# A change to a kernel

A Trainium2 kernel in raw Bass. Each change is traced through the code before it is run; then its result is given, and at the end why.

## The inputs

From the reference program:

~~~python
D_MODEL = 1024
BATCH = 1
SEQ = 256
DEPTH = 1
HEAD_DIM = 64
SB_HEADS = 8
MB_HEADS = 8
SB_WIDTH = SB_HEADS * HEAD_DIM
MB_WIDTH = MB_HEADS * HEAD_DIM
SB_QBLOCK = 128
MB_BLOCK = 256
MB_TOPK = 3
MB_QCHUNK = 64
REL_BUCKETS = 32
REL_MAX_DIST = 128
IN_WIDTH = 3 * SB_WIDTH + 3 * MB_WIDTH + 2 * D_MODEL
N_EXPERTS = 64
N_GROUPS = 8
TOPK_GROUPS = 4
TOPK_EXPERTS = 8
EXPERT_FF = 256
SHARED_FF = 256
ROUTED_SCALE = 2.5
MOE_ROW_BLOCK = 256
N_MOD = 6
EPS = 1e-6
NEG = -1e30
D_CONV = D_MODEL
CONV_WIDTH = 3
MLA_HEADS = 8
QK_NOPE = 128
QK_ROPE = 64
V_HEAD = 128
Q_LORA = 256
KV_LORA = 128
ROPE_THETA = 10000.0
Q_BLOCK = 128
MEM_LEN = 256
MEM_HEADS = 4
MEM_HEAD_DIM = D_MODEL // MEM_HEADS
N_EXPERTS_2 = 16
EXPERT_FF_2 = 1024
CAPACITY_FACTOR = 2
IN_COLS = 3 * D_CONV + Q_LORA + KV_LORA + QK_ROPE + 2 * D_MODEL
_drawn_inputs = setup_inputs
def setup_inputs(seed=0):
    out = dict(first_inputs(seed))
    for name, value in second_inputs(seed + 1).items():
        if name != "x":
            out[name + "_2"] = value
    return out
def setup_inputs(seed=0):
    import zlib
    import numpy as np
    out = dict(_drawn_inputs(seed))
    spreads = {}
    factors = {'norm_mix_g_2': 2.917,
     'conv_b_2': 4.249,
     'q_norm_g_2': 8.0,
     'kv_norm_g_2': 8.0,
     'b_gate_2': 8.0,
     'norm_mem_g_2': 8.0,
     'norm_memkv_g_2': 8.0,
     'norm_moe_g_2': 10.209,
     'norm_final_g_2': 8.031}
    for name, (base, spread) in spreads.items():
        noise = np.random.default_rng([zlib.crc32(name.encode()), seed]).standard_normal(out[name].shape)
        drawn = base * np.exp(spread * noise) if base else spread * noise
        out[name] = __import__('jax').numpy.asarray(drawn.astype(out[name].dtype))
    for name, factor in factors.items():
        out[name] = (out[name] * factor).astype(out[name].dtype)
    return out
~~~

## The kernel

This version passes the check below. Parts that the changes do not touch are left out, as marked.

~~~python
import math
from contextlib import ExitStack
import numpy as np
import concourse.bass as bass
from concourse import mybir
F32 = mybir.dt.float32
F32R = mybir.dt.float32r
I32 = mybir.dt.int32
ALU = mybir.AluOpType
ACT = mybir.ActivationFunctionType
AX = mybir.AxisListType.X
P = 128
D = 1024
KT = D // P
T = 256
TT = T // P
EPS = 1e-6
NEG = -1e30
HEADS = 8
HD = 64
E1, FF1, SLOTS1 = 64, 256, 64
GROUPS, TOPK = 8, 8
PAIRS_PER_TURN = 2
TURNS1 = E1 // (2 * PAIRS_PER_TURN)
EXTRA = T * TOPK // SLOTS1
ITEMS = E1 + EXTRA + 4
FAR = 1.0e6
E2, FF2, CAP2 = 16, 1024, 32
TURNS2 = E2 // 4
MLA_NOPE, MLA_ROPE, MLA_V = 128, 64, 128
QL, KVL = 256, 128
MEMH = 4
RING, SLOT = 6, 4096
BANKS = 7
PAD = 383
VEC = {}
for _name, _rows in (("c", 8), ("b_ada", 48), ("norm1_g", 8), ("norm2_g", 8), ("final_g", 8), ("norm_mix_g_2", 8),
                     ("norm_mem_g_2", 8), ("norm_memkv_g_2", 8), ("norm_moe_g_2", 8), ("norm_final_g_2", 8)):
    VEC[_name] = (sum(n for _, n in VEC.values()), _rows)
VEC2 = {}
for _name, _rows in (("b_gate_2", 16), ("conv_w_2", 24), ("conv_b_2", 8), ("q_norm_g_2", 2), ("kv_norm_g_2", 1),
                     ("rel_bias", 8)):
    VEC2[_name] = (sum(n for _, n in VEC2.values()), _rows)
C_ID, C_BEFORE, C_ONES, C_BEFORE2, C_AFTER, C_IOTA, C_SEL, C_PIDX = 0, 128, 256, 384, 512, 640, 768, 769
C_WIDTH = 770
R_COS, R_SIN, R_PERM, R_WIDTH = 0, 256, 512, 640
# ... lines 47 to 50 left out
    before = (r[:, None] < r[None, :]).astype(np.float32)
# ... lines 52 to 58 left out
    half = MLA_ROPE // 2
# ... lines 60 to 75 left out
ADA_FIRST, ADA = 4, 12
IN_A = {}
START = "aakaakkk"
CHUNKS_A = [("w_ada" if _x == "a" else "w_mem_kv_2", 512 * START[:_i].count(_x), 512, 8) for _i, _x in enumerate(START)]
# ... lines 80 to 85 left out
CHUNKS_B = [("w_in_2", 3072, 512, 8), ("w_in_2", 0, 512, 8), ("w_in_2", 512, 512, 8), ("w_uq_2", 0, 1536, 2), ("w_ukv_2", 0, 2048, 1)]
# ... lines 87 to 89 left out
WHOLE = ("w_ada", "shared_gu", "w_down_sh", "w_uq_2", "w_ukv_2")
def slots_of(chunks, base):
    at, m = [], base
    for c in chunks:
        at.append(m)
        m += 1 if c[0] in WHOLE else 2
    return at, m
SLOT_A, NA = slots_of(CHUNKS_A, 0)
SLOT_B, NAB = slots_of(CHUNKS_B, NA)
NB = NAB - NA
SPLIT = [("a", n) for n, c in enumerate(CHUNKS_A) if c[0] not in WHOLE] + \
        [("b", n) for n, c in enumerate(CHUNKS_B) if c[0] not in WHOLE]
SPLIT_AT = {x: k for k, x in enumerate(SPLIT)}
JOBS = ["vec"] + [f"memT{j}" for j in range(4)] + [f"xT{j}" for j in range(4)] + ["ms0", "ms1"]
# ... lines 104 to 116 left out
JOBS += [f"hN{j}" for j in range(4)] + ["shg", "shu", "rank1", "count1", "start1", "tabT", "item", "eidx"]
JOBS += ["ms3", "ms4", "cq", "ckv"] + [f"xc{j}" for j in range(2)] + ["msq"] + [f"xc{j}" for j in range(2, 4)]
JOBS += [f"qn{j}" for j in range(4)] + [f"qr{j}" for j in range(2)] + [f"kn{j}" for j in range(4)] + \
        [f"v{j}" for j in range(4)] + [f"rot{j}" for j in range(3)]
# ... lines 121 to 126 left out
        JOBS += [f"fill{2 * _s + 1}"]
    if _s >= 2:
        JOBS += [f"lo{_s - 2}"]
JOBS += [f"conv{j}" for j in range(4)] + [f"mla{j}" for j in range(4)] + ["mix0", "mix1", "mix2", "ms5", "mix3"]
JOBS += [f"mq{j}" for j in range(4)]
for _s in range(MEMH + 1):
    if _s < MEMH:
        JOBS += [f"mS{_s}"]
    if _s >= 1:
        JOBS += [f"mP{_s - 1}", f"mO{_s - 1}"]
JOBS += ["mo0", "mo1", "mo2", "ms6", "mo3", "route2"] + [f"gN{j}" for j in range(4)]
JOBS += ["affT", "selT", "rank2"]
JOBS2 = ["ms7"] + [f"oN{j}" for j in range(4)]
AT, _next = {}, 0
for _name in JOBS + JOBS2:
    if _name == "ms3" and _next % BANKS == 3:
        _next += 1
    AT[_name] = (_next % BANKS, sum(b == _next % BANKS for b, _ in AT.values()))
    _next += 1
assert len(AT) == len(JOBS) + len(JOBS2)
def last_uses(names):
    return list({AT[n][0]: n for n in names}.values())
def build(nc, a, out):
    ctx = ExitStack()
    with ctx:
        def sb(name, shape, dt=F32):
            return ctx.enter_context(nc.sbuf_tensor(name, shape, dt))
        def sem(name):
            return ctx.enter_context(nc.semaphore(name))
# ... lines 156 to 160 left out
        NBUF, BUF = 13, KT * T
# ... lines 162 to 169 left out
        small = sb("small", [P, 192])
        rbias = sb("router_bias_rows", [P, E1])
        tab_i = sb("item_table", [1, 64], I32)
        psum = ctx.enter_context(nc.psum_tensor("psum", [P, 8, 512], F32))
        bias_dram = nc.dram_tensor("bias_rows", (HEADS, P, PAD), F32, kind="Internal").ap()
        def buf(i, n=BUF, off=0):
            return arena[:, i * BUF + off:i * BUF + off + n]
        def buf_r(i, n=BUF, off=0):
            return arena_r[:, i * BUF + off:i * BUF + off + n]
        def tiles(i, n=KT):
            return buf(i, n * T).rearrange("p (k t) -> p k t", t=T)
        ident = cst[:, C_ID:C_ID + P]
        before = cst[:, C_BEFORE:C_BEFORE + P]
        after = cst[:, C_AFTER:C_AFTER + P]
        ones = cst[:, C_ONES:C_ONES + P]
        mask3 = cst[:, C_BEFORE:C_BEFORE + 3 * P]
        iota = cst[:, C_IOTA:C_IOTA + P]
        xT, hT = tiles(0), tiles(1)
        QK = tiles(2, 16)
        V1 = buf(4).rearrange("p (t f) -> p t f", t=TT)
        G1 = tiles(5, 16)
        OT = tiles(7)
# ... lines 192 to 195 left out
        sq, sq_g = [tiles(8), tiles(9)], tiles(7)
# ... lines 197 to 213 left out
        rstd_lo = buf(8, 2 * T, 1024)
        def rstd_of(n):
            return buf(8, T, (n % 2) * T)
        gs = small[:, 8:24]
# ... lines 218 to 247 left out
        at_p = [buf(10, 512, 0), buf(10, 512, 512)]
        at_pT = [buf(10, 512, 1024), buf(10, 512, 1536)]
        mx2 = small[:, 24:28].rearrange("p (i t) -> p i t", i=2)
        sm2 = small[:, 28:32].rearrange("p (i t) -> p i t", i=2)
        mqT, moT = tiles(8), tiles(9)
        wr2 = buf(5, KT * E2).rearrange("p (k e) -> p k e", k=KT)
        yn = tiles(4)
        rt2 = rt[:, 0:TT * E2].rearrange("p (t e) -> p t e", t=TT)
        sel2 = rt[:, 64:64 + TT * E2]
        sil2 = buf(6, 256, 1024)
        aT2 = [buf(4, 256, 256 * e).rearrange("p (k c) -> p k c", c=CAP2) for e in range(4)]
        zeros = buf(4, P, 1024)
        def tiles_r(i):
            return buf_r(i).rearrange("p (k t) -> p k t", t=T)
        PARTS = {"mem": (tiles_r(7), tiles_r(10)), "h1": (tiles_r(0), tiles_r(1)), "O": (tiles_r(8), tiles_r(7)),
                 "merged": (tiles_r(9), tiles_r(2)), "h4": (tiles_r(2), tiles_r(1)), "conv": (tiles_r(2), tiles_r(5)),
                 "mla": (tiles_r(1), tiles_r(6)), "yn": (tiles_r(2), tiles_r(4)), "h5": (tiles_r(2), tiles_r(1)),
                 "mo": (tiles_r(3), tiles_r(9))}
        WHOLE_X = {"mem": memT, "h1": hT, "O": OT, "merged": merged, "h4": hT, "conv": gbT, "mla": oT, "yn": yn, "h5": hT, "mo": moT}
        PART_AT = {x: i for i, x in enumerate(PARTS)}
        def vcol(name, k):
            table, off = (VEC, 0) if name in VEC else (VEC2, P)
            return vec[:, off + table[name][0] + k:off + table[name][0] + k + 1]
        def vcols(name):
            table, off = (VEC, 0) if name in VEC else (VEC2, P)
            return vec[:, off + table[name][0]:off + table[name][0] + table[name][1]]
        rows_in, x_in, mem_in, cst_in = sem("vector_rows_arrived"), sem("x_arrived"), sem("mem_arrived"), sem("constants_arrived")
        bias_out, bias_in = sem("bias_rows_written"), sem("bias_table_arrived")
        wr1_in, rope_in, wr2_in = sem("router1_arrived"), sem("rope_arrived"), sem("router2_arrived")
        out_done = sem("output_written")
        load_a = [sem(f"ring_slot{i}_loaded_a") for i in range(RING)]
        load_b = [sem(f"ring_slot{i}_loaded_b") for i in range(RING)]
        used_a, used_b = sem("chunks_used_a"), sem("chunks_used_b")
        bank_full = [sem(f"bank{i}_full") for i in range(BANKS)]
        bank_free = [sem(f"bank{i}_free") for i in range(BANKS)]
        squares_ready, mean_ready, rstd_ready, normed = (sem(n) for n in ("squares_ready", "mean_ready", "rstd_ready", "normed"))
        dve_step, act_step = sem("dve_step"), sem("act_step")
        rows_zeroed, csil_ready, cs32_ready, mod_full, mod_ready = (
            sem(n) for n in ("rows_zeroed", "c_silu_ready", "c_silu_wide_ready", "mod_columns_full", "mod_ready"))
        relb_ready, bias_staged = sem("rel_bias_wide_ready"), sem("bias_staged")
        sb_abs, sb_soft, sb_rest, sb_arg, sb_exp, sb_a = (
            sem(n) for n in ("sb_abs_ready", "sb_softplus_ready", "sb_log_rest_ready", "sb_log_a_ready", "sb_exp_ready", "sb_a_ready"))
        at_max, at_exp, at_p_ready = sem("softmax_max_ready"), sem("softmax_exp_ready"), sem("softmax_p_ready")
        gates_exp, gates_ready = sem("gates_exp_ready"), sem("gates_ready")
        merged_ready, x_ready = sem("merged_ready"), sem("residual_ready")
        act_func = sem("act_value_ready")
        w_high, w_low = sem("weights_high_ready"), sem("weights_low_ready")
        x_high, x_low = sem("activation_high_ready"), sem("activation_low_ready")
        again_in = sem("x_arrived_again")
        sh_ready, route_ready = sem("shared_hidden_ready"), sem("routing_step_ready")
        table_ready = sem("item_table_ready")
        hn_high = sem("h_rows_high_ready")
        y_high0, y_high1, y_copied = sem("y0_high_ready"), sem("y1_high_ready"), sem("y_split")
        p_ready, gathered, g_copied = sem("onehot_ready"), sem("gathered"), sem("gather_copied")
        gu_copied, turned, sil_ready, aT_ready = sem("gu_copied"), sem("gu_transposed"), sem("silu_ready"), sem("hidden_ready")
        y0_done, pT_done, pT_copied, scattered = (sem(n) for n in ("y0_done", "onehot_transposed", "onehot_copied", "scattered"))
        acc_ready, acc_read = sem("accumulators_ready"), sem("accumulators_read")
        act_squares = sem("squares_by_scalar_ready")
        q_scaled, rope_done, conv_ready = sem("low_rank_normed"), sem("rotated"), sem("convolved")
        p2_ready, gathered2, g2_copied, pwT2_done, pwT2_copied, gu2_copied, turned2, sil2_ready, aT2_ready, y20_copied, y21_copied, scattered2 = (
            sem(n + "_moe2") for n in ("onehot_ready", "gathered", "gather_copied", "weights_transposed", "weights_copied", "gu_copied",
                                       "gu_transposed", "silu_ready", "hidden_ready", "y0_copied", "y1_copied", "scattered"))
        block = ctx.enter_context(nc.Block())
        def bank(name):
            return psum[:, AT[name][0], :]
        def full(eng, name):
            eng.wait_ge(bank_full[AT[name][0]], AT[name][1] + 1)
            return bank(name)
        def evacuated(eng, name):
            eng.wait_ge(bank_free[AT[name][0]], AT[name][1] + 1)
        def frees(ins, name):
            ins.then_inc(bank_free[AT[name][0]], 1)
        def where(chunk_id):
            part, n = chunk_id
            chunks, at, base, loads = (CHUNKS_A, SLOT_A, 0, load_a) if part == "a" else (CHUNKS_B, SLOT_B, NA, load_b)
            s = at[n] % RING
            return s, loads[s], 16 * sum(pieces(chunks[m]) for m in range(n + 1) if at[m] % RING == s)
        def pieces(spec):
            return 2 if spec[0] == "shared_gu" or spec[:3] == ("w_in_2", 3072, 512) else 1
        def split_views(k, q):
            s = where(SPLIT[k])[0]
            c = slice(q * SLOT // 4, (q + 1) * SLOT // 4)
            return ring[:, s, c], ring_r[:, s, c], ring_r[:, (s + 1) % RING, c]
        @block.sync
        def _(sp):
# ... lines 333 to 389 left out
                    s = (NA + NB + c) % RING
                    sp.wait_ge(used_b, i * 24 + (NB + c - RING + 1))
                    if c < 16:
                        dst = ring[:, s, :].rearrange("p (g k) -> p g k", g=2)
                        for g, w in enumerate(("w_exp_gate_2", "w_exp_up_2")):
                            src = a[w][0, i * 4 + c // 4].rearrange("(p k) f -> p (k f)", p=P)
                            sp.dma_start(dst[:, g], src[:, (c % 4) * 2 * FF2:((c % 4) + 1) * 2 * FF2]).then_inc(load_b[s], 16)
                    else:
                        dst = ring[:, s, :].rearrange("p (e f) -> p e f", e=4)
                        for j in range(4):
                            sp.dma_start(dst[:, j], a["w_exp_down_2"][0, i * 4 + j, (c - 16) * P:(c - 15) * P, :])\
                              .then_inc(load_b[s], 16)
            for j in range(2):
                evacuated(sp, f"oN{2 * j + 1}")
                sp.dma_start(out[0, j * P:(j + 1) * P, :], buf(6, D, j * D)).then_inc(out_done, 16)
            sp.wait_ge(out_done, 32)
        def arrived(eng, chunk_id):
            _, done, value = where(chunk_id)
            eng.wait_ge(done, value)
        def arrived_moe1(eng, i, c):
            s = (NA + c) % RING
            base = sum(pieces(CHUNKS_A[m]) for m in range(len(CHUNKS_A)) if SLOT_A[m] % RING == s)
            eng.wait_ge(load_a[s], i * 32 + 16 * (base + 2))
        def arrived_moe2(eng, i, c):
            s = (NA + NB + c) % RING
            base = sum(pieces(CHUNKS_B[m]) for m in range(len(CHUNKS_B)) if SLOT_B[m] % RING == s)
            parts = [2] * 16 + [4] * 8
            mine = [m for m in range(24) if (NA + NB + m) % RING == s]
            eng.wait_ge(load_b[s], i * (16 * sum(parts[m] for m in mine)) + 16 * (base + sum(parts[m] for m in mine if m <= c)))
        @block.gpsimd
        def _(pool):
            pool.dma_start(cst[:, :], a["cst"]).then_inc(cst_in, 16)
            pool.dma_start(rbias[:, :], a["router_bias"][0:1, :].to_broadcast([P, E1])).then_inc(cst_in, 16)
            pool.dma_start(onehot[0:32, :], a["buckets"]).then_inc(cst_in, 16)
            pool.wait_ge(bias_staged, 2 * HEADS)
            pool.dma_start(bias_dram.rearrange("h p c -> p h c"), bias_st).then_inc(bias_out, 16)
            pool.wait_ge(bias_out, 16)
            skew = bass.AP(bias_dram.tensor, P - 1, [[PAD - 1, P], [P * PAD, HEADS], [1, T]])
            pool.dma_start(biasT, skew).then_inc(bias_in, 16)
            evacuated(pool, "av7")
            pool.dma_start(xN, a["x"][0].rearrange("(t p) f -> p t f", p=P)).then_inc(again_in, 16)
            pool.wait_ge(at_exp, HEADS)
            pool.dma_start(wr1, a["w_router"][0].rearrange("(k p) e -> p k e", p=P)).then_inc(wr1_in, 16)
            evacuated(pool, "route1")
            pool.dma_start(rope, a["rope"]).then_inc(rope_in, 16)
            pool.wait_ge(x_low, 2 * PART_AT["yn"] + 2)
            evacuated(pool, "mix0")
            pool.dma_start(wr2, a["w_router_2"][0].rearrange("(k p) e -> p k e", p=P)).then_inc(wr2_in, 16)
        @block.scalar
        def _(act):
            A = nc.scalar.activation
            def copy_out(name, dst, src=None):
                src = full(act, name) if src is None else src
                frees(A(dst, src, ACT.Copy), name)
            turns_a = [None]
            def high(k, quarters=range(4)):
                if k >= len(SPLIT):
                    return
                for q in quarters:
# ... lines 449 to 459 left out
                    whole, _, hi = split_views(k, q)
                    A(hi, whole, ACT.Copy).then_inc(w_high, 1)
            def x_high_part(name, half):
                k = slice(4 * half, 4 * half + 4)
                A(PARTS[name][0][:, k, :], WHOLE_X[name][:, k, :], ACT.Copy).then_inc(x_high, 1)
            def normed_high(name, n):
                for half in range(2):
                    act.wait_ge(normed, 2 * n + half + 1)
                    x_high_part(name, half)
            act.wait_ge(rows_zeroed, 1)
# ... lines 470 to 484 left out
            for dst, nm in ((memT, "memT"), (xT, "xT")):
                for j in range(4):
                    copy_out(f"{nm}{j}", dst[:, 2 * j:2 * j + 2, :], full(act, f"{nm}{j}").rearrange("p (k t) -> p k t", t=T))
            def rms_act(n):
                act.wait_ge(mean_ready, n + 1)
                A(rstd_of(n), rstd_of(n), ACT.Ln).then_inc(act_step, 1)
                act.wait_ge(act_step, n + 1)
                A(rstd_of(n), rstd_of(n), ACT.Exp, scale=-0.5).then_inc(rstd_ready, 1)
            rms_act(0)
            rms_act(1)
            def ada_copy(n):
                if n >= 2:
                    act.wait_ge(mod_full, n - 1)
                copy_out(f"ada{n}", ada_rows[n % 2])
# ... lines 499 to 533 left out
            for s in range(HEADS + 2):
                high(11 + s // 2, (2 * (s % 2), 2 * (s % 2) + 1))
                if s < HEADS:
                    ps = full(act, f"z{s}")
                    if s >= 1:
                        act.wait_ge(sb_rest, s)
                    A(sc_L, ps[:, 0:W3], ACT.Abs, scale=HD ** -0.5).then_inc(sb_abs, 1)
                    act.wait_ge(sb_abs, 3 * s + 1)
                    A(sc_L, sc_L, ACT.Exp, scale=-1.0).then_inc(sb_abs, 1)
                    act.wait_ge(sb_abs, 3 * s + 2)
                    act.wait_ge(cst_in, 48)
                    A(sc_L, sc_L, ACT.Ln, bias=ones[:, 0:1]).then_inc(sb_abs, 1)
                    act.wait_ge(at_max, s + 1)
                    A(sc_p[s % 2][:, 0:P], sc_p[s % 2][:, 0:P], ACT.Exp, bias=mx1[:, s % 2, 0:1],
# ... lines 548 to 554 left out
                if 1 <= s <= HEADS:
                    h = s - 1
                    act.wait_ge(sb_arg, s)
                    A(sc_a[h % 2], sc_a[h % 2], ACT.Exp).then_inc(sb_exp, 1)
                    copy_out(f"pT{h}", sc_pT[h % 2], full(act, f"pT{h}")[:, 0:W3])
                if s >= 2:
# ... lines 561 to 570 left out
            for q in (0, 2, 1, 3):
                A(G1[:, 4 * q:4 * q + 4, :], G1[:, 4 * q:4 * q + 4, :], ACT.Sigmoid).then_inc(gates_ready, 1)
            for half in range(2):
                act.wait_ge(merged_ready, 2 * half + 2)
# ... lines 575 to 581 left out
            for k in range(KT):
                if k % 4 == 0:
                    act.wait_ge(normed, 4 + k // 4 + 1)
                A(hT[:, k, :], hT[:, k, :], ACT.Identity, bias=mod[:, 24 + k:25 + k]).then_inc(act_func, 1)
            act.wait_ge(route_ready, 1)
            A(rt[:, 0:P], rt[:, 0:P], ACT.Exp, scale=-1.0).then_inc(act_func, 1)
            for j in range(4):
                nm = f"hN{j}"
# ... lines 590 to 592 left out
                dst = hN_hi[:, t, :].rearrange("p (k c) -> p c k", k=KT)[:, 64 * half:64 * half + 64, :]
                A(dst, full(act, nm).rearrange("p (c k) -> p c k", k=KT), ACT.Copy).then_inc(hn_high, 1)
            frees(A(shg_s, full(act, "shg").rearrange("p (k t) -> p k t", t=T), ACT.Silu), "shg")
            act.wait_ge(table_ready, 1)
# ... lines 597 to 599 left out
            with act.Fori(0, turns1) as i:
                for j in range(PAIRS_PER_TURN):
                    act.wait_ge(used_a, i * 6 + (NA + 3 * j + 2))
                    A(gu_s, psum[:, 5, :], ACT.Copy).then_inc(gu_copied, 1)
                    act.wait_ge(turned, i * 2 + (j + 1))
                    act.wait_ge(aT_ready, i * 2 + (j + 1))
                    A(sil1, psum[:, 6, 0:256], ACT.Silu).then_inc(sil_ready, 1)
                    act.wait_ge(pT_copied, i * 2 + (j + 1))
                    act.wait_ge(y0_done, i * 2 + (j + 1))
                    A(y_hi[:, 0:512], psum[:, 4, :], ACT.Copy, scale=wslot[:, j:j + 1]).then_inc(y_high0, 1)
                    act.wait_ge(used_a, i * 6 + (NA + 3 * j + 3))
                    A(y_hi[:, 512:D], psum[:, 7, :], ACT.Copy, scale=wslot[:, j:j + 1]).then_inc(y_high1, 1)
            kb = SPLIT_AT[("b", 0)]
            for j in range(4):
                act.wait_ge(acc_read, j + 1)
                A(sq[1][:, 2 * j:2 * j + 2, :], xT[:, 2 * j:2 * j + 2, :], ACT.Square).then_inc(act_squares, 1)
            high(kb)
            rms_act(3)
# ... lines 618 to 625 left out
            act.wait_ge(q_scaled, 1)
            A(rstd_lo, rstd_lo, ACT.Ln).then_inc(act_func, 1)
            act.wait_ge(act_func, 10)
            A(rstd_lo, rstd_lo, ACT.Exp, scale=-0.5).then_inc(act_func, 1)
            for j in range(2, 4):
                copy_out(f"xc{j}", xcT[:, 2 * j:2 * j + 2, :], full(act, f"xc{j}").rearrange("p (k t) -> p k t", t=T))
# ... lines 632 to 680 left out
            for g in (g_conv, g_mla):
                for half in range(2):
                    A(g[:, 4 * half:4 * half + 4, :], g[:, 4 * half:4 * half + 4, :], ACT.Sigmoid).then_inc(gates_ready, 1)
            high(kb + 13)
            high(kb + 14)
# ... lines 686 to 714 left out
            for t in range(TT):
                ins = A(rt2[:, t, :], bank("route2")[:, t * E2:(t + 1) * E2], ACT.Exp, bias=mx2[:, 0, t:t + 1],
                        accum_out=sm2[:, 0, t:t + 1])
            frees(ins, "route2")
            for j in range(4):
                nm = f"gN{j}"
                t, half = j // 2, j % 2
                dst = hN[:, t, :].rearrange("p (k c) -> p c k", k=KT)[:, 64 * half:64 * half + 64, :]
                frees(A(dst, full(act, nm).rearrange("p (c k) -> p c k", k=KT), ACT.Copy), nm)
            act.sem_inc(y20_copied, 1)
            with act.Fori(0, TURNS2) as i:
                for e in range(4):
                    act.wait_ge(used_b, i * 24 + (NB + 4 * e + 4))
                    A(gu_s, psum[:, 5 + 2 * (e % 2), :], ACT.Copy).then_inc(gu2_copied, 1)
                    act.wait_ge(turned2, i * 4 + (e + 1))
                    act.wait_ge(aT2_ready, i * 4 + (e + 1))
                    A(sil2.rearrange("p (f c) -> p f c", c=64),
                      psum[:, 6, :].rearrange("p (f c) -> p f c", c=P)[:, :, 0:64], ACT.Silu).then_inc(sil2_ready, 1)
                act.wait_ge(used_b, i * 24 + (NB + 24))
                act.wait_ge(scattered2, i + 1)
                A(y_s[:, 0:512], psum[:, 5, :], ACT.Copy).then_inc(y20_copied, 1)
            rms_act(7)
        @block.vector
        def _(dve):
            V = nc.vector
            steps = [0]
            def step(ins):
                ins.then_inc(dve_step, 1)
                steps[0] += 1
                return steps[0]
            def after_step(n=None):
                dve.wait_ge(dve_step, steps[0] if n is None else n)
            def low_part(k, quarters=range(4)):
                if k >= len(SPLIT):
                    return
                for q in quarters:
                    dve.wait_ge(w_high, 4 * k + q + 1)
                    whole, lo, hi = split_views(k, q)
                    V.tensor_tensor(lo, whole, hi.bitcast(F32), ALU.subtract).then_inc(w_low, 1)
            def x_low_part(name, half):
                k = slice(4 * half, 4 * half + 4)
                dve.wait_ge(x_high, 2 * PART_AT[name] + half + 1)
                hi, lo = PARTS[name]
                V.tensor_tensor(lo[:, k, :], WHOLE_X[name][:, k, :], hi[:, k, :].bitcast(F32), ALU.subtract).then_inc(x_low, 1)
# ... lines 759 to 773 left out
            step(V.tensor_tensor(g_sq, vcols("final_g"), vcols("final_g"), ALU.mult))
            def squares(src, sqb, j, gain_sq=None):
                if gain_sq is None:
                    k = slice(2 * j, 2 * j + 2)
                    V.tensor_tensor(sqb[:, k, :], src[:, k, :], src[:, k, :], ALU.mult).then_inc(squares_ready, 1)
                    return
                for k in (2 * j, 2 * j + 1):
                    ins = V.scalar_tensor_tensor(sqb[:, k, :], src[:, k, :], gain_sq[:, k:k + 1], src[:, k, :], ALU.mult, ALU.mult)
                ins.then_inc(squares_ready, 1)
            def mean(n):
                name = f"ms{n}"
                ps = full(dve, name)
                frees(V.tensor_scalar(rstd_of(n), ps[:, 0:T], 1.0 / D, EPS, ALU.mult, ALU.add), name)
                evacuated(dve, name)
                dve.sem_inc(mean_ready, 1)
            def scaled(n, dst, src, gain, shift=None):
                dve.wait_ge(rstd_ready, n + 1)
                for k in range(KT):
                    ins = V.scalar_tensor_tensor(dst[:, k, :], src[:, k, :], gain(k), rstd_of(n), ALU.mult, ALU.mult)
                    if shift is not None:
                        step(ins)
                    elif k % 4 == 3:
                        ins.then_inc(normed, 1)
                if shift is not None:
                    after_step()
                    for k in range(KT):
                        ins = V.tensor_scalar(dst[:, k, :], dst[:, k, :], shift(k), None, ALU.add)
                        if k % 4 == 3:
                            ins.then_inc(normed, 1)
            for j in range(4):
                evacuated(dve, f"memT{j}")
# ... lines 805 to 815 left out
            NF = 4 * ADA_FIRST
# ... lines 817 to 884 left out
            for j in range(4):
                dve.wait_ge(gates_ready, 2 + 2 * (j // 2))
                ps = full(dve, f"brs_{j}").rearrange("p (k t) -> p k t", t=T)
                frees(V.tensor_tensor(merged[:, 2 * j:2 * j + 2, :], ps, G1[:, 2 * j:2 * j + 2, :], ALU.mult), f"brs_{j}")
# ... lines 889 to 901 left out
            def residual(name, m0, gate):
                ps = full(dve, name)
                for t in range(2):
                    ins = V.scalar_tensor_tensor(xT[:, m0 + t, :], ps[:, t * T:(t + 1) * T], gate(m0 + t), xT[:, m0 + t, :],
                                                 ALU.mult, ALU.add)
                frees(ins, name)
# ... lines 908 to 913 left out
            def rows_low(j):
                t, half = j // 2, j % 2
                v = lambda ap: ap[:, t, :].rearrange("p (k c) -> p c k", k=KT)[:, 64 * half:64 * half + 64, :]
                ps = full(dve, f"hN{j}")
                dve.wait_ge(hn_high, j + 1)
                frees(V.tensor_tensor(v(hN_lo), ps.rearrange("p (c k) -> p c k", k=KT), v(hN_hi32), ALU.subtract), f"hN{j}")
# ... lines 920 to 1058 left out
            def onehots(col0):
                for t in range(TT):
                    for j in range(4):
                        r = items[:, 0, t, bass.ds(col0 + j, 1)]
                        w = items[:, 1, t, bass.ds(col0 + j, 1)]
                        c = slice(SLOTS1 * j, SLOTS1 * (j + 1))
                        V.tensor_scalar(Pg1[:, t, c], iota[:, 0:SLOTS1], r, None, ALU.is_equal)
                        ins = V.tensor_scalar(Pw1[:, t, c], iota[:, 0:SLOTS1], r, w, ALU.is_equal, ALU.mult)
                ins.then_inc(p_ready, 1)
            def gather_copy(quarter, count):
                dve.wait_ge(gathered, count)
                V.tensor_copy(xg1[:, 2 * quarter:2 * quarter + 2, :],
                              psum[:, 4 + 3 * (quarter % 2), :].rearrange("p (k c) -> p k c", k=2)).then_inc(g_copied, 1)
            def transposed_copy(pair, count):
                dve.wait_ge(pT_done, count)
                V.tensor_copy(wslot[:, pair:pair + 1], psum[:, 6, T:T + 1])
                V.tensor_copy(PT1[pair], psum[:, 6, 0:T]).then_inc(pT_copied, 1)
# ... lines 1076 to 1101 left out
            def add_accumulated(j, gate):
                for m in (2 * j, 2 * j + 1):
                    ps = psum[:, m // 2, (m % 2) * T:(m % 2) * T + T]
                    if gate is None:
                        ins = V.tensor_tensor(xT[:, m, :], ps, xT[:, m, :], ALU.add)
                    else:
                        ins = V.scalar_tensor_tensor(xT[:, m, :], ps, gate(m), xT[:, m, :], ALU.mult, ALU.add)
                ins.then_inc(acc_read, 1)
            for j in range(4):
                add_accumulated(j, lambda m: mod[:, 40 + m:41 + m])
                dve.wait_ge(acc_read, j + 1)
                squares(xT, sq_g, j, g_sq)
            kb = SPLIT_AT[("b", 0)]
# ... lines 1115 to 1126 left out
            scaled(3, xT, xT, lambda k: vcol("final_g", k))
            dve.wait_ge(normed, 8)
            scaled(4, hT, xT, lambda k: vcol("norm_mix_g_2", k))
            x_low_part("h4", 0)
# ... lines 1131 to 1162 left out
            low_part(kb + 3)
            def softmax_max(name, h, scale):
                ps = full(dve, name)
                step(V.tensor_reduce(mx2[:, h % 2, :], ps.rearrange("p (t k) -> p t k", t=TT), AX, ALU.max, negate=True))
                after_step()
                V.tensor_scalar(mx2[:, h % 2, :], mx2[:, h % 2, :], scale, None, ALU.mult).then_inc(at_max, 1)
            def softmax_norm(name, h):
                evacuated(dve, name)
                step(V.reciprocal(sm2[:, h % 2, :], sm2[:, h % 2, :]))
                after_step()
                p = at_p[h % 2]
                V.tensor_scalar(p[:, 0:T], p[:, 0:T], sm2[:, h % 2, 0:1], None, ALU.mult)
                V.tensor_scalar(p[:, T:2 * T], p[:, T:2 * T], sm2[:, h % 2, 1:2], None, ALU.mult).then_inc(at_p_ready, 1)
            def conv_tile(k):
                y, v = low[:, k % 2, :], xcT[:, k, :]
                step(V.tensor_scalar(y, v, vcol("conv_w_2", 8 + k), vcol("conv_b_2", k), ALU.mult, ALU.add))
                after_step()
                step(V.scalar_tensor_tensor(y[:, 1:T], v[:, 0:T - 1], vcol("conv_w_2", k), y[:, 1:T], ALU.mult, ALU.add))
                after_step()
                step(V.scalar_tensor_tensor(y[:, 0:T - 1], v[:, 1:T], vcol("conv_w_2", 16 + k), y[:, 0:T - 1], ALU.mult, ALU.add))
                after_step()
                V.tensor_tensor(gbT[:, k, :], y, gbT[:, k, :], ALU.mult).then_inc(conv_ready, 1)
# ... lines 1185 to 1202 left out
            low_part(kb + 13)
            dve.wait_ge(gates_ready, 8)
            for j in range(4):
                ps = full(dve, f"conv{j}").rearrange("p (k t) -> p k t", t=T)
# ... lines 1207 to 1221 left out
            def plain_residual(name, m0):
                ps = full(dve, name).rearrange("p (k t) -> p k t", t=T)
                frees(V.tensor_tensor(xT[:, m0:m0 + 2, :], ps, xT[:, m0:m0 + 2, :], ALU.add), name)
# ... lines 1225 to 1281 left out
            with dve.Fori(0, TURNS2) as i:
                dve.wait_ge(pwT2_done, i + 1)
                for t in range(TT):
                    for j in range(4):
                        r = items[:, 0, t, bass.ds(i * 4 + j, 1)]
                        w = items[:, 1, t, bass.ds(i * 4 + j, 1)]
                        c = slice(CAP2 * j, CAP2 * (j + 1))
                        V.tensor_scalar(Pg[:, t, c], iota[:, 0:CAP2], r, None, ALU.is_equal)
                        ins = V.tensor_scalar(Pw[:, t, c], iota[:, 0:CAP2], r, w, ALU.is_equal, ALU.mult)
# ... lines 1291 to 1297 left out
                for e in range(4):
                    dve.wait_ge(sil2_ready, i * 4 + (e + 1))
                    V.tensor_tensor(aT2[e].rearrange("p (h f) c -> p f h c", h=2),
                                    sil2.rearrange("p (f h c) -> p f h c", f=4, h=2),
                                    psum[:, 6, :].rearrange("p (f g h c) -> p f g h c", f=4, g=2, h=2)[:, :, 1], ALU.mult)\
                     .then_inc(aT2_ready, 1)
                dve.wait_ge(used_b, i * 24 + (NB + 24))
                dve.wait_ge(scattered2, i + 1)
                V.tensor_copy(y_s[:, 512:D], psum[:, 7, :]).then_inc(y21_copied, 1)
            dve.wait_ge(scattered2, TURNS2 + 1)
            for j in range(4):
                add_accumulated(j, None)
                dve.wait_ge(acc_read, 5 + j)
                squares(xT, sq[1], j)
            mean(7)
            scaled(7, hT, xT, lambda k: vcol("norm_final_g_2", k))
            oN = buf(6).rearrange("p (t f) -> p t f", t=TT)
            for j in range(4):
                ps = full(dve, f"oN{j}")
                frees(V.tensor_copy(oN[:, j // 2, 512 * (j % 2):512 * (j % 2) + 512], ps), f"oN{j}")
        @block.tensor
        def _(pe):
            mm = nc.tensor.matmul
            turn = nc.tensor.transpose
            opened = []
            def start(name):
                opened.append(name)
                b, use = AT[name]
                if use:
                    pe.wait_ge(bank_free[b], use)
                return bank(name)
            def done(ins, name):
                ins.then_inc(bank_full[AT[name][0]], 1)
            def product(ps_of, w, x, rows=None):
                name, k0 = x
                hi, lo = (part[:, k0:k0 + w[0].shape[1], :] for part in PARTS[name])
                nk = w[0].shape[1]
                for k in range(nk):
                    if (k0 + k) % 4 == 0:
                        pe.wait_ge(x_low, 2 * PART_AT[name] + (k0 + k) // 4 + 1)
                    for i, (a_, b_) in enumerate(((w[0], hi), (w[0], lo), (w[1], hi))):
                        ins = ps_of(a_, b_, k, k == 0 and i == 0, k == nk - 1 and i == 2)
                return ins
            def project(name, w, x, m):
                ps = start(name)
                for t in range(2):
                    c = slice((m + t) * P, (m + t + 1) * P)
                    ins = product(lambda a_, b_, k, first, last: mm(ps[:, t * T:(t + 1) * T], a_[:, k, c], b_[:, k, :],
                                                                    start=first, stop=last), w, x)
                done(ins, name)
            def project_rows(name, w, x, t):
                ps = start(name)
                done(product(lambda a_, b_, k, first, last: mm(ps, b_[:, k, t * P:(t + 1) * P], a_[:, k, :],
                                                               start=first, stop=last), w, x), name)
            def project_whole(name, w, src, m):
                ps = start(name)
                nk = w.shape[1]
                for t in range(2):
                    for k in range(nk):
                        ins = mm(ps[:, t * T:(t + 1) * T], w[:, k, (m + t) * P:(m + t + 1) * P], src[:, k, :],
                                 start=(k == 0), stop=(k == nk - 1))
                done(ins, name)
            def mean_square(n, sqb, ks=range(KT)):
                ps = start(f"ms{n}") if ks[0] == 0 else bank(f"ms{n}")
                base = 4 * n + (1 - 4) * (n > 4)
                for k in ks:
                    if k % 2 == 0:
                        pe.wait_ge(squares_ready, base + k // 2 + 1)
                    ins = mm(ps[:, 0:T], ones, sqb[:, k, :], start=(k == 0), stop=(k == KT - 1))
                if k == KT - 1:
                    done(ins, f"ms{n}")
            def chunk(part, n):
                name, _, cols, k = (CHUNKS_A if part == "a" else CHUNKS_B)[n]
                s = where((part, n))[0]
                v = lambda ap: ap[:, 0:k * cols].rearrange("p (k c) -> p k c", k=k)
                if name in WHOLE:
                    arrived(pe, (part, n))
                    return v(ring[:, s, :])
                pe.wait_ge(w_low, 4 * SPLIT_AT[(part, n)] + 4)
                return v(ring_r[:, (s + 1) % RING, :]), v(ring_r[:, s, :])
            chunk_a = lambda n, cols=None: chunk("a", n)
            chunk_b = lambda n, cols=None: chunk("b", n)
            def used(sem_, slots=2):
                pe.sem_inc(sem_, slots)
# ... lines 1382 to 1400 left out
            def columns(n):
                evacuated(pe, f"ada{n}")
                for b in range(4):
                    m = 4 * n + b
                    ins = mm(psum[:, 7, m:m + 1], ada_rows[n % 2][:, b * P:(b + 1) * P], sel_col, start=True, stop=True)
                ins.then_inc(mod_full, 1)
# ... lines 1407 to 1531 left out
            def rows_of_h(prefix):
                for j in range(4):
                    ps = start(f"{prefix}{j}")
                    t, half = j // 2, j % 2
                    for k in range(4):
                        ins = turn(ps[:, k * P:(k + 1) * P], hT[:, 4 * half + k, t * P:(t + 1) * P], ident)
                    done(ins, f"{prefix}{j}")
# ... lines 1539 to 1565 left out
            OH, CH = rt[0:64, 1440:1472], rt[0:64, 1472:1504]
# ... lines 1567 to 1592 left out
            def scatter1(pair, m0, m1):
                for m in range(m0, m1):
                    for y in (y_hi, y_lo):
                        ins = mm(acc(m), y[:, m * P:(m + 1) * P], PT1[pair], start=False, stop=False, skip_group_check=True)
                return ins
            def gather1(quarter):
                for k in range(2):
                    for t in range(TT):
                        for h in (hN_hi, hN_lo):
                            kk = 2 * quarter + k
                            ins = mm(psum[:, 4 + 3 * (quarter % 2), k * T:(k + 1) * T], h[:, t, kk * P:(kk + 1) * P], Pg1[:, t, :],
                                     start=(t == 0 and h is hN_hi), stop=(t == TT - 1 and h is hN_lo))
                ins.then_inc(gathered, 1)
            def onehot_turn(pair):
                for t in range(TT):
                    turn(psum[:, 6, t * P:(t + 1) * P], Pg1_32[:, t, pair * P:(pair + 1) * P], ident)
                for t in range(TT):
                    ins = mm(psum[:, 6, T:T + 1], Pw1[:, t, pair * P:(pair + 1) * P], ones[:, 0:1], start=(t == 0), stop=(t == TT - 1))
                ins.then_inc(pT_done, 1)
# ... lines 1612 to 1668 left out
            for ps, sqb, ready, base in ((p3, sq[1], act_squares, 0), (p4, sq_g, squares_ready, 12)):
# ... lines 1670 to 1673 left out
                done(ins, "ms3" if ready is act_squares else "ms4")
            pe.wait_ge(acc_read, 4)
            w = chunk_b(0)
            project("cq", w, ("h4", 0), 0)
# ... lines 1678 to 1694 left out
            HQ = MLA_NOPE + MLA_ROPE
# ... lines 1696 to 1714 left out
            HK = MLA_NOPE + MLA_V
# ... lines 1716 to 1742 left out
            def fill(n):
                nonlocal w_f
                if n % 2 == 0:
                    w_f = chunk_b(5 + n // 2, 512)
                project(f"fill{n}", w_f, ("h4", 0), 2 * (n % 2))
                if n % 2:
                    full(pe, f"fill{n}")
                    used(used_b)
# ... lines 1751 to 1837 left out
            pe.wait_ge(wr2_in, 16)
            pe.wait_ge(normed, 14)
            ps = start("route2")
            for t in range(TT):
# ... lines 1842 to 1865 left out
            def gather(half, done_sem):
                for k in range(4):
                    for t in range(TT):
                        kk = 4 * half + k
                        ins = mm(psum[:, 4, k * P:(k + 1) * P], hN[:, t, kk * P:(kk + 1) * P], Pg[:, t, :],
                                 start=(t == 0), stop=(t == TT - 1))
                ins.then_inc(done_sem, 1)
            def weights_turn(done_sem):
                for t in range(TT):
                    ins = turn(psum[:, 6, t * P:(t + 1) * P], Pw[:, t, :], ident)
                ins.then_inc(done_sem, 1)
            def scatter(m0, wT):
                for m in range(m0, m0 + 4):
                    ins = mm(acc(m), y_s[:, m * P:(m + 1) * P], wT, start=False, stop=False, skip_group_check=True)
                return ins
# ... lines 1881 to 1884 left out
            with pe.Fori(0, TURNS2) as i:
# ... lines 1886 to 1892 left out
                for e in range(4):
# ... lines 1894 to 1912 left out
                    for f in range(4):
                        ins = turn(psum[:, 6, f * P:(f + 1) * P], gu_s[:, f * P:(f + 1) * P], ident)
                    ins.then_inc(turned2, 1)
                pe.wait_ge(aT2_ready, i * 4 + 5)
                for c in range(16, 24):
                    arrived_moe2(pe, i, c)
                    w = ring[:, (NA + NB + c) % RING, :].rearrange("p (e f) -> p e f", e=4)
                    k = c - 16
                    for half in range(2):
                        for e in range(4):
                            ins = mm(psum[32 * e:32 * e + 32, 5 + 2 * half, :], aT2[e][:, k, :],
                                     w[:, e, half * 512:(half + 1) * 512], start=(k == 0), stop=(k == KT - 1))
                    ins.then_inc(used_b, 1)
                pe.wait_ge(y20_copied, i + 2)
                scatter(0, PwT)
                pe.wait_ge(y21_copied, i + 2)
                scatter(4, PwT).then_inc(scattered2, 1)
            pe.wait_ge(acc_read, 8)
            mean_square(7, sq[1])
            pe.wait_ge(normed, 16)
            for j in range(4):
                ps = start(f"oN{j}")
                t, half = j // 2, j % 2
                for k in range(4):
                    ins = turn(ps[:, k * P:(k + 1) * P], hT[:, 4 * half + k, t * P:(t + 1) * P], ident)
                done(ins, f"oN{j}")
            assert opened == JOBS + JOBS2, [x for x in zip(opened, JOBS + JOBS2) if x[0] != x[1]][:3]
_OUTS = [((1, T, D), "float32")]
def kernel(**inputs):
    import numpy as _np
    import concourse.bacc as _bacc
    from concourse import mybir as _mybir
    from concourse.bass_utils import run_bass_kernel_spmd as _run
    nc = _bacc.Bacc("TRN2", target_bir_lowering=False, num_devices=1)
    arrays, aps = {}, {}
    for name, value in {**inputs, **shape_tables()}.items():
        x = _np.ascontiguousarray(value)
        arrays[f"in_{name}_dram"] = x
        aps[name] = nc.dram_tensor(f"in_{name}_dram", x.shape, _mybir.dt.from_np(x.dtype), kind="ExternalInput").ap()
    out = nc.dram_tensor("out_0_dram", _OUTS[0][0], _mybir.dt.from_np(_np.dtype(_OUTS[0][1])), kind="ExternalOutput").ap()
    build(nc, aps, out)
    r = _run(nc, [arrays], core_ids=[0])
    return r.results[0]["out_0_dram"]
~~~

## The check

Each version is built for the chip and then run in the instruction-level simulator with its race detector on. The run must end, and the outputs must be finite and agree with the reference within bounds. A version can fail by a data race, a semaphore race, a deadlock, NaN or inf, wrong values, a read of memory that it has not written, or a refusal by the build. The simulator fills memory that was never written with NaN and refuses most reads of bytes that still belong to an earlier tile.

## Change 1, to the kernel above

~~~diff
--- before.py
+++ after.py
@@ -136,10 +136,10 @@
         JOBS += [f"mP{_s - 1}", f"mO{_s - 1}"]
 JOBS += ["mo0", "mo1", "mo2", "ms6", "mo3", "route2"] + [f"gN{j}" for j in range(4)]
 JOBS += ["affT", "selT", "rank2"]
-JOBS2 = ["ms7"] + [f"oN{j}" for j in range(4)]
+JOBS2 = ["ms7", "oN0", "rstdT", "oN1", "oN2", "oN3"]
 AT, _next = {}, 0
 for _name in JOBS + JOBS2:
-    if _name == "ms3" and _next % BANKS == 3:
+    while _name in ("ms3", "ms7") and _next % BANKS <= 3:
         _next += 1
     AT[_name] = (_next % BANKS, sum(b == _next % BANKS for b, _ in AT.values()))
     _next += 1
@@ -257,6 +257,8 @@
         sil2 = buf(6, 256, 1024)
         aT2 = [buf(4, 256, 256 * e).rearrange("p (k c) -> p k c", c=CAP2) for e in range(4)]
         zeros = buf(4, P, 1024)
+        oN = buf(6).rearrange("p (t f) -> p t f", t=TT)
+        rstd_col = small[:, 0:2]
         def tiles_r(i):
             return buf_r(i).rearrange("p (k t) -> p k t", t=T)
         PARTS = {"mem": (tiles_r(7), tiles_r(10)), "h1": (tiles_r(0), tiles_r(1)), "O": (tiles_r(8), tiles_r(7)),
@@ -303,6 +305,7 @@
         y0_done, pT_done, pT_copied, scattered = (sem(n) for n in ("y0_done", "onehot_transposed", "onehot_copied", "scattered"))
         acc_ready, acc_read = sem("accumulators_ready"), sem("accumulators_read")
         act_squares = sem("squares_by_scalar_ready")
+        gained, dve_gained = sem("first_half_times_gain"), sem("second_half_times_gain")
         q_scaled, rope_done, conv_ready = sem("low_rank_normed"), sem("rotated"), sem("convolved")
         p2_ready, gathered2, g2_copied, pwT2_done, pwT2_copied, gu2_copied, turned2, sil2_ready, aT2_ready, y20_copied, y21_copied, scattered2 = (
             sem(n + "_moe2") for n in ("onehot_ready", "gathered", "gather_copied", "weights_transposed", "weights_copied", "gu_copied",
@@ -399,10 +402,11 @@
                         for j in range(4):
                             sp.dma_start(dst[:, j], a["w_exp_down_2"][0, i * 4 + j, (c - 16) * P:(c - 15) * P, :])\
                               .then_inc(load_b[s], 16)
-            for j in range(2):
-                evacuated(sp, f"oN{2 * j + 1}")
-                sp.dma_start(out[0, j * P:(j + 1) * P, :], buf(6, D, j * D)).then_inc(out_done, 16)
-            sp.wait_ge(out_done, 32)
+            for j in range(4):
+                t, half = j // 2, slice(512 * (j % 2), 512 * (j % 2) + 512)
+                evacuated(sp, f"oN{j}")
+                sp.dma_start(out[0, t * P:(t + 1) * P, half], oN[:, t, half]).then_inc(out_done, 16)
+            sp.wait_ge(out_done, 64)
         def arrived(eng, chunk_id):
             _, done, value = where(chunk_id)
             eng.wait_ge(done, value)
@@ -733,7 +737,19 @@
                 act.wait_ge(used_b, i * 24 + (NB + 24))
                 act.wait_ge(scattered2, i + 1)
                 A(y_s[:, 0:512], psum[:, 5, :], ACT.Copy).then_inc(y20_copied, 1)
-            rms_act(7)
+            for j in range(4):
+                act.wait_ge(acc_read, 5 + j)
+                A(sq[1][:, 2 * j:2 * j + 2, :], xT[:, 2 * j:2 * j + 2, :], ACT.Square).then_inc(act_squares, 1)
+                if j < 2:
+                    for k in (2 * j, 2 * j + 1):
+                        ins = A(hT[:, k, :], xT[:, k, :], ACT.Copy, scale=vcol("norm_final_g_2", k))
+            ins.then_inc(gained, 1)
+            A(rstd_col, full(act, "rstdT").rearrange("p (t c) -> p t c", t=TT)[:, :, 0], ACT.Ln).then_inc(act_step, 1)
+            act.wait_ge(act_step, 8)
+            frees(A(rstd_col, rstd_col, ACT.Exp, scale=-0.5), "rstdT")
+            evacuated(act, "rstdT")
+            for j in (1, 3):
+                frees(A(oN[:, j // 2, 512:D], full(act, f"oN{j}"), ACT.Copy, scale=rstd_col[:, j // 2:j // 2 + 1]), f"oN{j}")
         @block.vector
         def _(dve):
             V = nc.vector
@@ -1307,14 +1323,15 @@
             dve.wait_ge(scattered2, TURNS2 + 1)
             for j in range(4):
                 add_accumulated(j, None)
-                dve.wait_ge(acc_read, 5 + j)
-                squares(xT, sq[1], j)
+            dve.wait_ge(acc_read, 8)
+            for k in range(4, KT):
+                ins = V.tensor_scalar(hT[:, k, :], xT[:, k, :], vcol("norm_final_g_2", k), None, ALU.mult)
+            ins.then_inc(dve_gained, 1)
             mean(7)
-            scaled(7, hT, xT, lambda k: vcol("norm_final_g_2", k))
-            oN = buf(6).rearrange("p (t f) -> p t f", t=TT)
-            for j in range(4):
+            evacuated(dve, "rstdT")
+            for j in (0, 2):
                 ps = full(dve, f"oN{j}")
-                frees(V.tensor_copy(oN[:, j // 2, 512 * (j % 2):512 * (j % 2) + 512], ps), f"oN{j}")
+                frees(V.tensor_scalar(oN[:, j // 2, 0:512], ps, rstd_col[:, j // 2:j // 2 + 1], None, ALU.mult), f"oN{j}")
         @block.tensor
         def _(pe):
             mm = nc.tensor.matmul
@@ -1927,15 +1944,26 @@
                 scatter(0, PwT)
                 pe.wait_ge(y21_copied, i + 2)
                 scatter(4, PwT).then_inc(scattered2, 1)
-            pe.wait_ge(acc_read, 8)
-            mean_square(7, sq[1])
-            pe.wait_ge(normed, 16)
-            for j in range(4):
+            ps = start("ms7")
+            for k in range(KT):
+                if k % 2 == 0:
+                    pe.wait_ge(act_squares, 4 + k // 2 + 1)
+                ins = mm(ps[:, 0:T], ones, sq[1][:, k, :], start=(k == 0), stop=(k == KT - 1))
+            done(ins, "ms7")
+            for j in range(4):
+                if j < 2:
+                    pe.wait_ge((gained, dve_gained)[j], 1)
                 ps = start(f"oN{j}")
                 t, half = j // 2, j % 2
                 for k in range(4):
                     ins = turn(ps[:, k * P:(k + 1) * P], hT[:, 4 * half + k, t * P:(t + 1) * P], ident)
                 done(ins, f"oN{j}")
+                if j == 0:
+                    pe.wait_ge(mean_ready, 8)
+                    ps = start("rstdT")
+                    for t in range(TT):
+                        ins = turn(ps[:, t * P:(t + 1) * P], rstd_of(7)[:, t * P:(t + 1) * P], ident)
+                    done(ins, "rstdT")
             assert opened == JOBS + JOBS2, [x for x in zip(opened, JOBS + JOBS2) if x[0] != x[1]][:3]
 _OUTS = [((1, T, D), "float32")]
 def kernel(**inputs):
~~~

### Trace

1. Hunks in order.
 - JOBS2 becomes `["ms7", "oN0", "rstdT", "oN1", "oN2", "oN3"]`. The bank skip becomes `while _name in ("ms3", "ms7") and _next % BANKS <= 3`.
 - New names `oN` (buffer 6) and `rstd_col` (`small[:, 0:2]`).
 - New semaphores `gained` and `dve_gained`.
 - SP stores four half rows and waits for `out_done` 64.
 - ACT: `rms_act(7)` is replaced by squares into `sq[1]`, gain products into `hT`, Ln/Exp on a column pair from bank `rstdT`, and scaled evacuation of oN1 and oN3.
 - DVE: squares and `scaled(7, ...)` go. Gain products for k 4..7 come in, then `mean(7)`, then evacuation of oN0 and oN2.
 - PE: ms7 is written inline on `act_squares`, and an `rstdT` transposition job follows oN0.

2. Bank allocation. The loop leaves ms7 in bank 4, 5 or 6, because 0..3 are skipped. The exact value needs the left-out JOBS lines, so all three cases are kept.
 - ms7 = 4: oN0 5, rstdT 6, oN1 0, oN2 1, oN3 2.
 - ms7 = 5: oN0 6, rstdT 0, oN1 1, oN2 2, oN3 3.
 - ms7 = 6: oN0 0, rstdT 1, oN1 2, oN2 3, oN3 4.
 The use counts come from `AT.values()`, so skipped banks do not disturb them. For ms3, a former position of 3 moves to 4 as before. A position of 0..2 would now shift too, but every later job is looked up through `AT`, so the shift is consistent in the printed lines. The assertion compares names in order: ms7, oN0, rstdT, oN1, oN2, oN3. PE opens them in exactly that order.

3. Does ms7 collide with accumulators still being read? `add_accumulated` reads `psum[:, m // 2, ...]`, which is banks 0..3, while ms7 is in 4..6. In the last turn PE waited for `y20_copied` and `y21_copied` before its scatters, and for `aT2_ready` before the down products, so banks 5 and 6 have been read. The gather in bank 4 feeds that same turn's products, although its copy wait is in a left-out line. oN0 or rstdT in banks 0..3 come after PE waited for `act_squares` 8. That count needs ACT's `act.wait_ge(acc_read, 5 + j)` at j = 3, hence `acc_read` 8. No conflict there.

4. Semaphore counts.
 - `act_squares`: MoE 1 gives 4 (j = 0..3). The PE waits `4 + k // 2 + 1` are 5, 6, 7, 8 for k = 0, 2, 4, 6, and ACT's new increments reach 5..8. The `base` formula `4 * n + (1 - 4) * (n > 4)` confirms that only n = 3 went through ACT: four squares fewer, plus one for msq.
 - `mean_ready`: `mean(7)` makes it 8, and PE waits for 8.
 - `act_step`: each `rms_act(n)` adds one, so 7 before; the new Ln makes 8, matching `act.wait_ge(act_step, 8)`.
 - `out_done`: 4 x 16 = 64.
 The removed `normed` 16 and `rstd_ready` 8 have no remaining waiter in the printed code.

5. Do the new `hT` writes have order? ACT writes k = 0..3 after `acc_read` 5 and 6. DVE writes k = 4..7 after `acc_read` 8. Both follow DVE's `wait_ge(scattered2, TURNS2 + 1)`, so PE's MoE 2 work is finished; the gN transpositions that read `hT` preceded it on PE's in-order queue. PE reads k 0..3 after `gained` and k 4..7 after `dve_gained`. For j = 2 and 3 both waits have already been passed. Each increment sits on the last instruction of its group, and the Trainium skill calls ScalarE and VectorE strict FIFO. Closed.

6. Is there a cycle? PE: ms7 waits for ACT squares, which wait only for DVE's `acc_read`. oN0 waits for `gained`. PE then waits for `mean_ready` 8; DVE reaches `mean(7)` after its gain products and needs only ms7 full. rstdT then fills, ACT runs Ln and Exp and frees it, and DVE passes `evacuated(dve, "rstdT")`. oN1 also waits for `dve_gained`, which DVE increments before `mean(7)`; apart from that, oN1..oN3 need only old bank frees, since the new tail gives each job its own bank. Nothing waits in a circle.

7. Legality. A ScalarE read of PSUM with step is allowed, as is a `[P, 1]` scale; `A(y_hi..., ACT.Copy, scale=wslot...)` already has that form. Each transposition of `rstd_of(7)[:, t * P:(t + 1) * P]` is 128 x 128 fp32 against `ident`. The SP half-row views match: `out[0, t*P:(t+1)*P, half]` and `oN[:, t, half]` are both [128, 512].

8. Which columns hold the transposed mean? `mean(7)` writes mean square plus EPS for 256 tokens into `rstd_of(7)`, the same on every partition because `ones` is the stationary operand. PE does `turn(ps[:, t * P:(t + 1) * P], ...)` for t = 0, 1. So columns 0..127 receive tokens 0..127 on the partitions, and columns 128..255 receive tokens 128..255. Nothing writes columns 256..511 for this job.

9. Which columns does ACT read? `full(act, "rstdT")` returns `bank(name)`, which is `psum[:, AT[name][0], :]`, 512 columns wide. `.rearrange("p (t c) -> p t c", t=TT)` with TT = 2 gives c = 256. `[:, :, 0]` therefore selects columns 0 and 256. Is column 256 another copy of token tile 1? No: step 8 ends at column 255, and the right column was 128. The second statistic is taken from whatever the bank held earlier.

10. What is in column 256? The skill's PSUM account says a first matmul clears written bits, not data, and that unwritten bytes keep their old, readable data.
 - rstdT in bank 6: the last content is `turn(psum[:, 6, f * P:(f + 1) * P], gu_s...)` with f = 2, a gate pre-activation on each partition, of either sign. The SiLU only reads it.
 - rstdT in bank 0: column 256 is accumulator m = 1, token 0.
 - rstdT in bank 1: column 256 is accumulator m = 3, token 0.
 Both accumulators hold MoE sums over 128 feature partitions, of either sign, or zero if nothing reached that token.
 These bytes were written earlier in the kernel, so the access is not one to never-written memory. PE is also ordered after their readers.

11. Consequence. `ACT.Ln` of column 256 meets negative numbers on many of the 128 partitions and gives NaN (a zero would give minus infinity, then infinity after `Exp` with scale -0.5). `rstd_col[:, 1:2]` is then NaN there. DVE's j = 2 and ACT's j = 3 multiply by `rstd_col[:, j // 2:...]`, so output rows 128..255 carry NaN. Rows 0..127 use column 0 and are right. Only if every stale value happened to be positive would the result be finite and wrong.

12. Remaining places. `rstd_col` is written by ACT's Ln and Exp, and both readers wait through `evacuated(..., "rstdT")` after Exp. Earlier users of `small[:, 0:2]` stand in left-out lines, long before this tail. `oN` in buffer 6 overlaps `sil2` at 1024..1279, whose last DVE read precedes `scattered2`; oN2 and oN3 write after that.

13. Weighing. Synchronisation, banks and shapes hold in the printed lines. The certain fault is the split of a 512-wide bank into two 256-wide parts while the data lies at a spacing of 128. It strikes on every schedule. Mixed-sign stale values into Ln make NaN the expected first symptom, with finite wrong values as the lesser chance and a complaint about the stale read smaller still.

Verdict before the run: it produces NaN or inf (chance of passing: 3 in 100).

### Result

The version produced NaN or inf.

~~~text
NonfiniteError: dt.float32@psum_set+3072:[[4096, 128], [256, 2]]_acted has 61 nan elements, 23.828125%
~~~

## Trying a fix

Step 9 of the trace found it. Offset 3072 is 6 x 512, so `rstdT` is in bank 6; `[256, 2]` is its wrong column spacing. The 61 NaNs are 23.828125% of 256 results, fitting step 11's `Ln` of negatives. The repair must read columns 0 and 128.

~~~diff
--- before.py
+++ after.py
@@ -745,5 +745,5 @@
                         ins = A(hT[:, k, :], xT[:, k, :], ACT.Copy, scale=vcol("norm_final_g_2", k))
             ins.then_inc(gained, 1)
-            A(rstd_col, full(act, "rstdT").rearrange("p (t c) -> p t c", t=TT)[:, :, 0], ACT.Ln).then_inc(act_step, 1)
+            A(rstd_col, full(act, "rstdT")[:, 0:TT * P].rearrange("p (t c) -> p t c", t=TT)[:, :, 0], ACT.Ln).then_inc(act_step, 1)
             act.wait_ge(act_step, 8)
             frees(A(rstd_col, rstd_col, ACT.Exp, scale=-0.5), "rstdT")
~~~

Cutting the bank to its 256 written columns first makes the split 2 x 128, so `Ln` sees two positive means plus `EPS`, and both halves of `rstd_col` become finite. The output shape stays [128, 2], and no wait or count changes. The remaining risk is a fault after `Ln` that the stop hid: a race on `small[:, 0:2]` or `oN`, or a wrong bank count. The printed waits cover those, so a pass is likely. Chance of passing: 91 in 100.

The patched version passed the check.

The pass confirms that cutting the bank to its written 256 columns cures the fault; it does not isolate the other hunks, and the patched version was not run on a chip. Nothing of the change is given up, and no order is added. The forecast's "The printed waits cover those" claims too much: earlier users of `small[:, 0:2]` stand in left-out lines, so for them this was a guess. "The repair must read columns 0 and 128" is also too strict: the mean is the same on every partition before the transposition, so any one column of 0..127 and any one of 128..255 would do.

## Why change 1 failed

The deciding rule, that a job's result must be read from columns that the job wrote, comes from the code; the Trainium skill's PSUM page adds that unwritten bytes keep their old, readable data. Before the change no such read existed: the tail used `rstd_of(7)` in SBUF, alike on every partition, in `scaled(7, ...)`. A chip with the unpatched read would give output rows 128 to 255 a wrong factor or NaN too (not run).

The trace in hindsight. Steps 8 and 9 decided it and hold. Step 10's bank 6 case is the one that the run selected, and step 11 foresaw the symptom. Recounted: `act_squares` 5 to 8, `mean_ready` 8, `out_done` 64, and six tail jobs on seven banks hold; `act_step` 8 agrees with the pass, though some calls of `rms_act` stand in left-out lines.

The result settles which of step 2's three layouts applies: ms7 in bank 4, oN0 in 5, rstdT in 6. Step 2 could not fix the bank because of left-out JOBS lines; step 3's gather copy and step 12's earlier users of `small[:, 0:2]` also rested on such lines. The patched version passed, so the check found no fault in the rest of the tail.

To carry over. When a result occupying part of a PSUM bank is read through a rearrange of the whole bank, compute the stride that the rearrange yields and compare it with the stride of the writes; slice to the written width first.
